# A change to a kernel

A Trainium2 kernel in Tile. Each change is traced through the code before it is run; then its result is given, and at the end why.

## The inputs

From the reference program:

~~~python
D_MODEL = 1024
BATCH = 1
SEQ = 1024
DEPTH = 1
PLE_DIM = 256
D_FF = 2816
CONV_CH = 512
CONV_K = 3
SSM_WIDTH = 512
SSM_GROUP = 16
SSM_GROUPS = SSM_WIDTH // SSM_GROUP
SSM_STATE = 64
ALPHA = (2.0 * DEPTH) ** 0.25
BETA = (8.0 * DEPTH) ** -0.25
LN_EPS = 1e-5
IN_COLS = 3 * CONV_CH + SSM_WIDTH + 2 * D_MODEL
kernel_name = "hybrid_conv_s5_macaron_deepnorm_block"
_first_inputs = setup_inputs
_narrow_inputs = setup_inputs
~~~

The reference program's inputs, by name, type and shape:

~~~text
x: float32 [1, 1024, 1024]
p: float32 [1, 1, 1024, 256]
ffn1_w_in: float32 [1, 1024, 5632]
ffn1_w_out: float32 [1, 2816, 1024]
ln1_g: float32 [1, 1024]
ln1_b: float32 [1, 1024]
mix_w_in: float32 [1, 1024, 4096]
conv_w: float32 [1, 3, 512]
conv_b: float32 [1, 512]
conv_w_out: float32 [1, 512, 1024]
ssm_lam_re: float32 [1, 32, 64]
ssm_lam_im: float32 [1, 32, 64]
ssm_log_step: float32 [1, 32]
ssm_b_re: float32 [1, 32, 64, 16]
ssm_b_im: float32 [1, 32, 64, 16]
ssm_c_re: float32 [1, 32, 16, 64]
ssm_c_im: float32 [1, 32, 16, 64]
ssm_d: float32 [1, 32, 16]
ssm_w_glu: float32 [1, 512, 2048]
mix_w_out: float32 [1, 1024, 1024]
ln2_g: float32 [1, 1024]
ln2_b: float32 [1, 1024]
ffn2_w_in: float32 [1, 1024, 5632]
ffn2_w_out: float32 [1, 2816, 1024]
ln3_g: float32 [1, 1024]
ln3_b: float32 [1, 1024]
ple_w_in: float32 [1, 256, 1024]
ple_w_gate: float32 [1, 1024, 1024]
ln4_g: float32 [1, 1024]
ln4_b: float32 [1, 1024]
~~~

## The kernel

This version passes the check below. Parts that the changes do not touch are left out, as marked.

~~~python
import math
from contextlib import ExitStack
import concourse.bass as bass
import concourse.tile as tile
from concourse import mybir
from concourse.masks import make_identity
F32 = mybir.dt.float32
F32R = mybir.dt.float32r
I32 = mybir.dt.int32
AF = mybir.ActivationFunctionType
ALU = mybir.AluOpType
P = 128
ALPHA = 2.0 ** 0.25
EPS = 1e-5
D = 1024
NT = 8
NK = 8
NFF = 22
MAGIC = 12582912.0
class Block:
    def __init__(self, ctx, tc):
        self.tc, self.nc = tc, tc.nc
        nc = self.nc
        self.bufs = dict(A8=14, Ws=7, Wh=3, Wl=3, H=4, O=4, T=6, E=3, pm=6, pt=2)
        self.sb = ctx.enter_context(tc.tile_pool(name="sb", bufs=1))
        self.ps = ctx.enter_context(tc.tile_pool(name="ps", bufs=1, space=bass.MemoryType.PSUM))
        self.dram = ctx.enter_context(tc.tile_pool(name="dram", bufs=1, space=bass.MemoryType.DRAM))
        self.region = None
        self.ident = self.c("ident", [P, P])
        make_identity(nc, self.ident)
    def open_region(self, name):
        self.close_region()
        self.region = ExitStack()
        self.rp = self.region.enter_context(self.tc.tile_pool(name=name, bufs=1))
    def close_region(self):
        if self.region is not None:
            self.region.close()
        self.region = None
    def r(self, tag, shape, bufs, dt=F32):
        return self.rp.tile(shape, dt, tag=tag, name=tag, bufs=bufs)
    def t(self, tag, shape, dt=F32, name=None):
        return self.sb.tile(shape, dt, tag=tag, name=name or tag, bufs=self.bufs[tag])
    def c(self, name, shape, dt=F32):
        return self.sb.tile(shape, dt, tag=name, name=name, bufs=1)
    def carve(self, tile_):
        used = [0]
        def take(shape, dt=F32):
            n = math.prod(shape[1:])
            v = tile_[0:shape[0], used[0]:used[0] + n]
            used[0] += n
            if dt != F32:
                v = v.bitcast(dt)
            if len(shape) == 3:
                v = v.rearrange("p (a b) -> p a b", b=shape[2])
            elif len(shape) == 4:
                v = v.rearrange("p (a b c) -> p a b c", b=shape[2], c=shape[3])
            return v
        return take
    def pm(self, shape=(P, 512)):
        return self.ps.tile(list(shape), F32, tag="pm", name="pm", bufs=self.bufs["pm"])
    def pt(self, shape=(P, 512)):
        return self.ps.tile(list(shape), F32, tag="pt", name="pt", bufs=self.bufs["pt"])
    def split(self, src, hi, lo, lo_eng=None):
        self.nc.scalar.copy(hi, src)
        (lo_eng or self.nc.vector).tensor_tensor(lo, src, hi.bitcast(F32), ALU.subtract)
    def stage(self, src, after=None):
        st = self.t("Ws", [P, 512])
        if after is not None:
            self.nc.gpsimd.tensor_copy(st[:, 0:1], after)
        self.nc.sync.dma_start(st, src)
        return st
    def split_w(self, st):
        wh, wl = self.t("Wh", [P, 512], F32R), self.t("Wl", [P, 512], F32R)
        self.split(st, wh, wl)
        return wh, wl
    def passes(self, ps, w, x, start):
        for k in range(4):
            sl = slice(k * P, (k + 1) * P)
            for i, (a, b) in enumerate(((0, 0), (0, 1), (1, 0))):
                self.nc.tensor.matmul(ps, w[a][:, sl], x[b](k), start=(start and k == 0 and i == 0),
                                      stop=(k == 3 and i == 2), skip_group_check=not start)
    def project(self, blocks, x, n_b):
        ps = [self.pm(), self.pm()]
        for kb in range(n_b):
            w = self.split_w(self.stage(blocks[kb]))
            for k in range(4):
                sl = slice(k * P, (k + 1) * P)
                for i, (a, b) in enumerate(((0, 0), (0, 1), (1, 0))):
                    for h in range(2):
                        self.nc.tensor.matmul(ps[h], w[a][:, sl], x(kb, h)[b](k),
                                              start=(kb == 0 and k == 0 and i == 0),
                                              stop=(kb == n_b - 1 and k == 3 and i == 2))
        return ps
    def load_row(self, src, hi, lo, after=None):
        for h in range(2):
            sl = slice(h * 512, (h + 1) * 512)
            self.split(self.stage(src[:, sl], after), hi[:, sl], lo[:, sl])
    def out_phase(self, hs, ws, acc, scale, bank, after=None):
        nc = self.nc
        n = len(hs)
        for s in range(NT):
            for dh in range(2):
                ps = bank()
                cols = slice(dh * 512, (dh + 1) * 512)
                for j in range(n):
                    (hh, hl), (wh, wl) = hs[j], ws[j]
                    for i, (a, b) in enumerate(((hh, wh), (hh, wl), (hl, wh))):
                        nc.tensor.matmul(ps, a[:, s * P:(s + 1) * P], b[:, cols],
                                         start=(j == 0 and i == 0), stop=(j == n - 1 and i == 2))
                nc.vector.scalar_tensor_tensor(acc[s][:, cols], ps, scale, acc[s][:, cols],
                                               ALU.mult, ALU.add)
            if after is not None:
                after(s)
    def normalize(self, acc):
        v = self.nc.vector
        def small(name, n, dt=F32):
            return self.sb.tile([P, n], dt, tag=name, name=name, bufs=2)
        st, mv = small("ln_st", 12), small("ln_mv", 2)
        for h in range(2):
            v.bn_stats(st[:, 6 * h:6 * h + 6], acc[:, h * 512:(h + 1) * 512])
        v.bn_aggr(mv, st.rearrange("p (a b) -> p a b", b=6))
        var, hv, y, t = (small(f"ln_{i}", 1) for i in "vhyt")
        v.tensor_scalar(var, mv[:, 1:2], EPS / ALPHA ** 2, None, ALU.add)
        v.tensor_scalar(hv, var, -0.5, None, ALU.mult)
        v.tensor_scalar(t.bitcast(I32), var.bitcast(I32), 1, None, ALU.logical_shift_right)
        v.tensor_scalar(y.bitcast(I32), t.bitcast(I32), -1, 0x5F3759DF, ALU.mult, ALU.add)
        for _ in range(4):
            v.scalar_tensor_tensor(t, y, hv, y, ALU.mult, ALU.mult)
            v.scalar_tensor_tensor(y, t, 1.5, y, ALU.add, ALU.mult)
        v.tensor_scalar(acc, acc, mv[:, 0:1], y, ALU.subtract, ALU.mult)
    def load_gb(self, g, b, name):
        gb = self.c(name, [P, 2, NK])
        self.nc.sync.dma_start(gb[:, 0, :], g)
        self.nc.sync.dma_start(gb[:, 1, :], b)
        return gb
    def features(self, t, gb, half, y):
        nc = self.nc
        ps = self.pt([P, 4, P])
        for k4 in range(4):
            k = half * 4 + k4
            nc.tensor.transpose(ps[:, k4, :], t[:, k * P:(k + 1) * P], self.ident)
        for k4 in range(4):
            k = half * 4 + k4
            nc.scalar.activation(y[:, k4, :], ps[:, k4, :], AF.Identity,
                                 bias=gb[:, 1, k:k + 1], scale=gb[:, 0, k:k + 1])
    def affine(self, acc, g, b):
        gps = self.nc.gpsimd
        for h in range(2):
            sl = slice(h * 512, (h + 1) * 512)
            gb = []
            for v in (g, b):
                tl = self.t("T", [P, 512], name="gb")
                gps.tensor_copy(tl[:, 0:1], acc[0][:, 0:1])
                self.nc.sync.dma_start(tl, v[sl].partition_broadcast(P))
                gb.append(tl)
            for s in range(NT):
                gps.tensor_tensor(acc[s][:, sl], acc[s][:, sl], gb[0], ALU.mult)
                gps.tensor_tensor(acc[s][:, sl], acc[s][:, sl], gb[1], ALU.add)
    def new_op(self, name):
        return self.t("A8", [P, 4, 512], F32R, name=name + "h"), self.t("A8", [P, 4, 512], F32R, name=name + "l")
    @staticmethod
    def op(pair):
        return (lambda k: pair[0][:, k, :]), (lambda k: pair[1][:, k, :])
    def plain_sink(self, blocks, gb):
        def sink(s, t):
            cols = slice((s % 4) * P, (s % 4 + 1) * P)
            for half in range(2):
                y = self.t("T", [P, 4, P])
                self.features(t, gb, half, y)
                hi, lo = blocks[half][s // 4]
                self.split(y, hi[:, :, cols], lo[:, :, cols])
        return sink
    def winograd_sink(self, xs, gb):
        kept = {}
        gps = self.nc.gpsimd
        def put(name, y, s):
            cols = slice((s % 4) * P, (s % 4 + 1) * P)
            hi, lo = xs[name]
            self.split(y, hi[:, :, cols], lo[:, :, cols])
        def sink(s, t):
            if s < 4:
                y = self.t("H", [P, 8, P], name="y")
                kept[s] = y
                for half in range(2):
                    self.features(t, gb, half, y[:, 4 * half:4 * half + 4])
                    put(("11", "21")[half], y[:, 4 * half:4 * half + 4], s)
                return
            b11, b21 = kept[s - 4][:, 0:4], kept[s - 4][:, 4:8]
            b12, b22 = self.t("T", [P, 4, P], name="b12"), self.t("T", [P, 4, P], name="b22")
            t1 = self.t("T", [P, 4, P], name="t1")
            self.features(t, gb, 0, b12)
            gps.tensor_tensor(t1, b12, b11, ALU.subtract)
            put("t1", t1, s)
            self.features(t, gb, 1, b22)
            put("22", b22, s)
            gps.tensor_tensor(b12, b22, b12, ALU.subtract)
            put("t3", b12, s)
            gps.tensor_tensor(t1, b22, t1, ALU.subtract)
            put("t2", t1, s)
            gps.tensor_tensor(t1, b21, t1, ALU.subtract)
            put("t4", t1, s)
        return sink
    def new_xs(self):
        return {n: self.new_op("x" + n) for n in ("11", "21", "t1", "t2", "t3", "22", "t4")}
    def first_operands(self, xT):
        nc = self.nc
        xs = self.new_xs()
        self.open_region("init")
        p = {}
        for n, kh, th in (("11", 0, 0), ("12", 0, 1), ("22", 1, 1), ("21", 1, 0)):
            for j in range(2):
                p[n, j] = self.r("xp", [P, 2, 512], 8)
                nc.sync.dma_start(p[n, j], xT[:, kh, th, 2 * j:2 * j + 2, :])
        def put(n, j, y):
            hi, lo = xs[n]
            self.split(y, hi[:, 2 * j:2 * j + 2], lo[:, 2 * j:2 * j + 2])
        tt = [self.t("H", [P, 2, 512], name="t1") for _ in range(2)]
        for j in range(2):
            put("11", j, p["11", j])
        for j in range(2):
            nc.gpsimd.tensor_tensor(tt[j], p["12", j], p["11", j], ALU.subtract)
            put("t1", j, tt[j])
        for j in range(2):
            nc.vector.tensor_tensor(tt[j], p["22", j], tt[j], ALU.subtract)
            put("t2", j, tt[j])
        for j in range(2):
            nc.gpsimd.tensor_tensor(p["12", j], p["22", j], p["12", j], ALU.subtract)
            put("t3", j, p["12", j])
        for j in range(2):
            put("21", j, p["21", j])
        for j in range(2):
            put("22", j, p["22", j])
        for j in range(2):
            nc.gpsimd.tensor_tensor(tt[j], p["21", j], tt[j], ALU.subtract)
            put("t4", j, tt[j])
        return xs
    def ffn(self, xs, w_in, w_out, acc, after):
        nc = self.nc
        gps, vec = nc.gpsimd, nc.vector
        def products(f):
            a11, a21, a22, a12 = (self.stage(w_in[i][kb]) for i, kb in
                                  ((f, 0), (NFF + f, 0), (NFF + f, 1), (f, 1)))
            b1, b3, b2, b4 = self.pm(), self.pm(), self.pm(), self.pm()
            def prod(ps, a, x, start=True):
                self.passes(ps, self.split_w(a), self.op(xs[x]), start)
            prod(b1, a11, "11")
            u2 = self.t("E", [P, 512], name="u2")
            nc.scalar.copy(u2, b1)
            s = self.t("Ws", [P, 512], name="s")
            gps.tensor_tensor(s, a21, a22, ALU.add)
            prod(b3, s, "t1")
            p5 = self.t("T", [P, 512], name="p5")
            nc.scalar.copy(p5, b3)
            gps.tensor_tensor(s, s, a11, ALU.subtract)
            prod(b2, s, "t2")
            vec.tensor_tensor(u2, b2, u2, ALU.add)
            gps.tensor_tensor(a21, a11, a21, ALU.subtract)
            prod(b4, a21, "t3")
            u3 = self.t("T", [P, 512], name="u3")
            vec.tensor_tensor(u3, b4, u2, ALU.add)
            gps.tensor_tensor(s, a12, s, ALU.subtract)
            prod(b1, a12, "21", start=False)
            g1 = self.t("E", [P, 512], name="g1")
            nc.scalar.activation(g1, b1, AF.Silu)
            prod(b3, s, "22", start=False)
            g2 = self.t("T", [P, 512], name="g2")
            vec.tensor_tensor(g2, b3, u2, ALU.add)
            nc.scalar.activation(g2, g2, AF.Silu)
            prod(b4, a22, "t4", start=False)
            vec.tensor_tensor(u2, b4, u2, ALU.add)
            gps.tensor_tensor(u3, u3, p5, ALU.add)
            vec.tensor_tensor(g1, g1, u2, ALU.mult)
            vec.tensor_tensor(g2, g2, u3, ALU.mult)
            return g1, g2
        def finish(gs):
            hh, hl = self.t("H", [P, D], F32R, name="hh"), self.t("H", [P, D], F32R, name="hl")
            for h in range(2):
                sl = slice(h * 512, (h + 1) * 512)
                self.split(gs[h], hh[:, sl], hl[:, sl])
            return hh, hl
        def load_out(f):
            wh, wl = self.t("O", [P, D], F32R, name="woh"), self.t("O", [P, D], F32R, name="wol")
            self.load_row(w_out[f * P:(f + 1) * P, :], wh, wl)
            return wh, wl
        prev = None
        for c in range(NFF // 2):
            hs, ws = [], []
            for j in range(2):
                f = 2 * c + j
                g = products(f)
                if j == 0 and prev is not None:
                    self.out_phase(*prev, acc, 0.5 / ALPHA, self.pt)
                hs.append(finish(g))
                ws.append(load_out(f))
            prev = (hs, ws)
        self.out_phase(*prev, acc, 0.5 / ALPHA, self.pm, after=after)
    def exp_small(self, out, x, n, tmp):
        nc = self.nc
        v = nc.vector
        xc, k, r, p, ki = (self.r1(f"{tmp}_{i}", [P, n], I32 if i == "ki" else F32)
                           for i in ("xc", "k", "r", "p", "ki"))
        v.tensor_scalar(xc, x, -88.0, 89.0, ALU.max, ALU.min)
        v.tensor_scalar(k, xc, 1.4426950408889634, MAGIC, ALU.mult, ALU.add)
        v.tensor_scalar(k, k, -MAGIC, None, ALU.add)
        v.scalar_tensor_tensor(r, k, -0.693359375, xc, ALU.mult, ALU.add)
        v.scalar_tensor_tensor(r, k, 2.12194440e-4, r, ALU.mult, ALU.add)
        v.tensor_scalar(p, r, 1.0 / 5040, None, ALU.mult)
        for c in (1.0 / 720, 1.0 / 120, 1.0 / 24, 1.0 / 6, 0.5, 1.0):
            v.scalar_tensor_tensor(p, p, c, r, ALU.add, ALU.mult)
        v.tensor_scalar(p, p, 1.0, None, ALU.add)
        v.tensor_scalar(k, k, 127.0, None, ALU.add)
        v.tensor_copy(ki, k)
        v.tensor_scalar(ki, ki, 23, None, ALU.logical_shift_left)
        v.tensor_tensor(out, p, ki.bitcast(F32), ALU.mult)
# ... lines 315 to 352 left out
    def r1(self, name, shape, dt=F32):
        return self.scratch(shape, dt)
    def cmul(self, v, outr, outi, ar, ai, br, bi, t0, t1):
        v.tensor_tensor(outr, ar, br, ALU.mult)
        v.tensor_tensor(t0, ai, bi, ALU.mult)
        v.tensor_tensor(outi, ar, bi, ALU.mult)
        v.tensor_tensor(t1, ai, br, ALU.mult)
        v.tensor_tensor(outr, outr, t0, ALU.subtract)
        v.tensor_tensor(outi, outi, t1, ALU.add)
    def ssm_params(self, prm, dsk):
        nc = self.nc
        v = nc.vector
        G = 16
# ... lines 366 to 413 left out
        v.tensor_tensor(u0, nr, lim, ALU.mult)
        v.tensor_tensor(qi, qi, u0, ALU.subtract)
        v.tensor_tensor(qi, qi, den, ALU.mult)
        self.s_q = (qr, qi)
    def ssm_quarter(self, q, uk, sT, prm):
        nc = self.nc
        gps, vec = nc.gpsimd, nc.vector
        g0 = 4 * q
        gs = slice(g0, g0 + 4)
        pw = [x[:, gs, :] for x in self.s_pw]
        B4 = [P, 4, 8, 16]
        take = self.carve(self.t("E", [P, 512], name="bc"))
        bc = take([P, 4, 64]).rearrange("p a (b c) -> p a b c", c=16)
        nc.sync.dma_start(bc, prm[:, q])
        cc = [bc[:, 2], bc[:, 3]]
        bbt = take([P, 2, 4, 16])
        t0, t1 = self.t("T", [P, 4, 16]), self.t("T", [P, 4, 16])
        self.cmul(gps, bbt[:, 0], bbt[:, 1], bc[:, 0], bc[:, 1],
                  *(x[:, gs].unsqueeze(2).broadcast_to([P, 4, 16]) for x in self.s_q), t0, t1)
        bb = [bbt[:, 0], bbt[:, 1]]
        def outer(dst, x, p0):
            xr, xi = (a.unsqueeze(2).broadcast_to(B4) for a in x)
            pr, pi = (a[:, :, p0:p0 + 8].unsqueeze(3).broadcast_to(B4) for a in pw)
            t0, t1 = self.t("T", B4), self.t("T", B4)
            self.cmul(gps, dst[:, 0], dst[:, 1], pr, pi, xr, xi, t0, t1)
        L = self.r("RR", [P, 2, 4, 8, 16], 3)
        outer(L, bb, 0)
        CP = self.r("RR", [P, 2, 4, 8, 16], 3)
# ... lines 442 to 449 left out
        for ri in range(2):
            gps.memset(bd[ri][0:64, :, 1], 0.0)
            gps.memset(bd[ri][64:128, :, 0], 0.0)
            for h in range(2):
                hp = slice(64 * h, 64 * h + 64)
                nc.scalar.mul(bd[ri][hp, :, h], CP[hp, ri], 1.0 if ri == 0 else -1.0)
        bbd = [self.t("T", [P, 4, 2, 16], name="bbd") for _ in range(2)]
        for ri in range(2):
            gps.memset(bbd[ri], 0.0)
            for h in range(2):
                hp = slice(64 * h, 64 * h + 64)
                nc.scalar.mul(bbd[ri][hp, :, h, :], bb[ri][hp], 1.0 if ri == 0 else -1.0)
                gd = self.dram.tile([8, 16, 240], F32, tag=f"gd{q}", name=f"gd{q}")
        gdv = gd.rearrange("(g h) j r -> (h j) g r", h=2)
        for g2 in range(0, 4, 2):
            gp = self.t("E", [32, 2, 15, 16], name="gp")
            gps.memset(gp[:, :, 0:7, :], 0.0)
            for g in (g2, g2 + 1):
                ps = self.pt([P, 512])[0:32, 0:128]
                lts = [b[:, g].rearrange("p a b -> p (a b)") for b in bbd]
                for ri in range(2):
# ... lines 471 to 483 left out
        z = [self.sb.tile([P, 2, 4, 1], F32, tag="rz", name="rz", bufs=3)]
# ... lines 485 to 488 left out
        while m < P:
# ... lines 490 to 494 left out
            if m < P:
                zn = self.sb.tile([P, 2, 4, 1], F32, tag="rz", name="rz", bufs=3)
                self.cmul(gps, zn[:, 0], zn[:, 1], zr, zi, zr, zi, t0[:, :, 0:1], t1[:, :, 0:1])
                z.append(zn)
        rho = self.t("T", [P, 4, P], name="rho")
        gps.tensor_copy(rho, self.s_rho[:, gs].unsqueeze(2).broadcast_to([P, 4, P]))
        gps.memset(rho[:, :, 0:1], 0.0)
        ub = self.t("O", [P, 8, P], name="ub")
        for h in range(2):
            ps = self.pt([P, 4, P])
            for g in range(4):
                nc.tensor.transpose(ps[:, g, :], uk[:, 4 * h + g].rearrange("p a b -> p (a b)"), self.ident)
            nc.scalar.copy(ub[:, 4 * h:4 * h + 4, :], ps)
        w = []
        for ri in range(2):
            ps = self.pt([P, 4, P])
            for g in range(4):
                for h in range(2):
                    nc.tensor.matmul(ps[64 * h:64 * h + 64, g, :], Bst[:, ri, g, 64 * h:64 * h + 64],
                                     ub[:, 2 * g + h, :], start=True, stop=True)
            w.append(ps)
        e = self.r("RR", [P, 2, 4, P], 3)
# ... lines 517 to 528 left out
        X = self.r("RR", [P, 2, 4, P], 3)
        gps.memset(X[:, :, :, 0:1], 0.0)
        n = P - 1
        ta, tb = self.t("T", [P, 4, P]), self.t("T", [P, 4, P])
        self.cmul(vec, X[:, 0, :, 1:], X[:, 1, :, 1:], vs[:, 0, :, :n], vs[:, 1, :, :n],
                  c[:, :, :n], s[:, :, :n], ta[:, :, :n], tb[:, :, :n])
        sg = self.t("O", [P, 8, 8, 16], name="sg")
        for b in range(2):
            ps = self.pt([P, 2, 256])
            for j in range(2):
                g = 2 * b + j
                for h in range(2):
                    o = ps[:, j, 128 * h:128 * h + 128]
                    nc.tensor.matmul(o, ub[:, 2 * g + h, :], Tm[:, 2 * g + h, :], start=True, stop=False)
                    for ri in range(2):
                        nc.tensor.matmul(o, X[:, ri, g, :], bd[ri][:, g, h].rearrange("p a b -> p (a b)"),
                                         start=False, stop=(ri == 1))
            for j in range(2):
                nc.scalar.activation(
                    sg[:, :, 4 * b + 2 * j:4 * b + 2 * j + 2, :].rearrange("p s g i -> p g s i"),
                    ps[:, j].rearrange("p (g s i) -> p g s i", g=2, s=8), AF.Gelu_apprx_tanh)
        if q < 2:
            st = self.t("A8", [P, 2, D], F32R, name="sT")
            hi, lo = st[:, 0, :], st[:, 1, :]
        else:
            hi, lo = self.t("H", [P, D], F32R, name="sTh"), self.t("H", [P, D], F32R, name="sTl")
        for h in range(2):
            ps = self.pt([P, 4, P])
            for s4 in range(4):
                nc.tensor.transpose(ps[:, s4, :], sg[:, 4 * h + s4].rearrange("p a b -> p (a b)"), self.ident)
            sl = slice(h * 512, (h + 1) * 512)
            pf = ps.rearrange("p a b -> p (a b)")
            self.split(pf, hi[:, sl], lo[:, sl])
        sT.append((hi, lo))
    def mixer(self, xb, a, spill):
# ... lines 564 to 573 left out
        uk = [self.t("H", [P, 8, 8, 16], name=f"uk{i}") for i in range(4)]
        for s in range(NT):
            ps = self.pm()
            cols = slice((s % 4) * P, (s % 4 + 1) * P)
            for k in range(NK):
                w, xx = self.op(wsu[k // 4]), x(k // 4, s // 4)
                for i, (p, q) in enumerate(((0, 0), (0, 1), (1, 0))):
                    nc.tensor.matmul(ps, xx[p](k % 4)[:, cols], w[q](k % 4),
                                     start=(k == 0 and i == 0), stop=(k == NK - 1 and i == 2))
            for q in range(4):
                nc.scalar.copy(uk[q][:, :, 7 - s, :],
                               ps[:, q * P:(q + 1) * P].rearrange("p (g j) -> p g j", j=16))
        self.ssm_params(a["ssm_prm"], a["ssm_dsk"])
        sT, qT, m1d, gs = [], [], [], []
        def conv_tile(ct):
            cc = self.project(a["w_mix"][4 + ct], x, 2)
            v = self.t("O", [P, NT, P], name="v")
            for h in range(2):
                nc.scalar.copy(v[:, 4 * h:4 * h + 4].rearrange("p a b -> p (a b)"), cc[h])
            ch = self.project(a["w_mix"][8 + ct], x, 2)
            for h in range(2):
                vv = v[:, 4 * h:4 * h + 4].rearrange("p a b -> p (a b)")
                nc.vector.tensor_tensor(vv, ch[h], vv, ALU.mult)
            wrap = self.sb.tile([P, 2, P], F32, tag="wrap", name="wrap", bufs=1)
            nc.vector.memset(wrap[:, :, 0:1], 0.0)
            nc.vector.tensor_copy(wrap[:, :, 1:P], v[:, 6:8, 0:P - 1])
            cb = self.project(a["w_mix"][ct], x, 2)
            qt = self.t("A8", [P, 2, D], F32R, name="qT")
            w = [self.cw[:, ct, i:i + 1] for i in range(4)]
            for h in range(2):
                z = self.t("T", [P, 4, P], name="z")
                nc.scalar.activation(z, v[:, 4 * h:4 * h + 4], AF.Identity, bias=w[3], scale=w[2])
                for lag in (1, 2):
                    tap = w[2 - lag]
                    if h == 0:
                        nc.vector.scalar_tensor_tensor(z[:, 0:lag], wrap[:, 2 - lag:2], tap, z[:, 0:lag],
                                                       ALU.mult, ALU.add)
                        nc.vector.scalar_tensor_tensor(z[:, lag:4], v[:, 0:4 - lag], tap, z[:, lag:4],
                                                       ALU.mult, ALU.add)
                    else:
                        nc.vector.scalar_tensor_tensor(z, v[:, 4 - lag:8 - lag], tap, z, ALU.mult, ALU.add)
                zf = z.rearrange("p a b -> p (a b)")
                nc.vector.tensor_tensor(zf, cb[h], zf, ALU.mult)
                self.split(zf, qt[:, 0, halves[h]], qt[:, 1, halves[h]])
            qT.append((qt[:, 0, :], qt[:, 1, :]))
        for ct in range(4):
            conv_tile(ct)
            self.ssm_quarter(ct, uk[ct], sT, a["ssm_bc"])
        for dt in range(8):
            gc = self.project(a["w_mix"][16 + dt], x, 2)
            yc = self.project(a["w_co"][dt], rows(qT), 1)
            md = self.dram.tile([P, D], F32, tag=f"m1_{dt}", name=f"m1_{dt}")
            for h in range(2):
                g = self.t("T", [P, 512], name="gc")
                nc.scalar.activation(g, gc[h], AF.Sigmoid)
                nc.vector.tensor_tensor(g, yc[h], g, ALU.mult)
                nc.sync.dma_start(md[:, halves[h]], g)
            m1d.append(md)
        self.open_region("res2")
        for dt in range(8):
            ps = self.project(a["w_mix"][24 + dt], x, 2)
            g = self.r("acc", [P, D], NT)
            for h in range(2):
                nc.scalar.activation(g[:, halves[h]], ps[h], AF.Sigmoid)
            gs.append(g)
        merged, wout = [], {}
        def out_row(dt, hi, lo):
            self.load_row(a["mix_w_out"][dt * P:(dt + 1) * P, :], hi, lo, after=gs[7][:, 0:1])
            wout[dt] = (hi, lo)
        for dt in range(8):
            ga = self.project(a["w_glu"][dt], rows(sT), 1)
            gb = self.project(a["w_glu"][8 + dt], rows(sT), 1)
            mt = self.t("A8", [P, 2, D], F32R, name="mt")
            for h in range(2):
                m1 = self.stage(m1d[dt][:, halves[h]])
                sg = self.t("T", [P, 512], name="sg")
                nc.scalar.activation(sg, gb[h], AF.Sigmoid)
                nc.vector.tensor_tensor(sg, ga[h], sg, ALU.mult)
                nc.gpsimd.tensor_tensor(sg, sg, gs[dt][:, halves[h]], ALU.mult)
                nc.gpsimd.tensor_tensor(sg, sg, m1, ALU.add)
                self.split(sg, mt[:, 0, halves[h]], mt[:, 1, halves[h]])
            merged.append((mt[:, 0, :], mt[:, 1, :]))
            if dt < 4:
                wt = self.t("A8", [P, 2, D], F32R, name="wt")
                out_row((7, 0, 1, 2)[dt], wt[:, 0, :], wt[:, 1, :])
        acc = []
        for s in range(NT):
            r = self.r("acc", [P, D], NT)
            nc.gpsimd.tensor_copy(r[:, 0:1], merged[s][0][:, 0:1].bitcast(F32))
            nc.sync.dma_start(r, spill[s])
            acc.append(r)
        for tag, dts in (("H", (3, 4)), ("O", (5, 6))):
            for dt in dts:
                out_row(dt, self.t(tag, [P, D], F32R, name="wt"), self.t(tag, [P, D], F32R, name="wt"))
        for chunk in ((7, 0, 1, 2, 3, 4), (5, 6)):
            args = ([merged[i] for i in chunk], [wout[i] for i in chunk], acc, 1.0 / ALPHA, self.pm)
            if chunk[0] == 7:
                self.out_phase(*args)
        return acc, args
    def run(self, a, out):
        nc = self.nc
        xs = self.first_operands(a["xT"])
        self.eye32 = self.c("eye32", [32, 16])
        nc.vector.tensor_tensor(self.eye32, self.ident[0:32, 0:16], self.ident[0:32, 16:32], ALU.add)
        self.cw = self.c("convw", [P, 4, 4])
        nc.sync.dma_start(self.cw, a["convw"])
        gbT = [self.load_gb(a[f"ln{i}_gT"], a[f"ln{i}_bT"], f"gbT{i}") for i in (1, 2, 3)]
        self.open_region("res")
        acc = []
        for s in range(NT):
            r = self.r("acc", [P, D], NT)
            nc.sync.dma_start(r, a["x_tok"][:, s, :])
            acc.append(r)
        def then(acc, make, sink):
            state = {}
            def after(s):
                if s == 0:
                    state["x"] = make()
                    state["sink"] = sink(state["x"])
                self.normalize(acc[s])
                state["sink"](s, acc[s])
            return state, after
        plain = lambda: [[self.new_op("x") for _ in range(2)] for _ in range(2)]
        state, after = then(acc, plain, lambda x: self.plain_sink(x, gbT[0]))
        self.ffn(xs, a["ffn1_w_in"], a["ffn1_w_out"], acc, after)
        self.affine(acc, a["ln1_g"], a["ln1_b"])
        spill = []
        for s in range(NT):
            sp = self.dram.tile([P, D], F32, tag=f"x1_{s}", name=f"x1_{s}")
            nc.sync.dma_start(sp, acc[s])
            spill.append(sp)
        acc, last = self.mixer(state["x"], a, spill)
        state, after = then(acc, self.new_xs, lambda x: self.winograd_sink(x, gbT[1]))
        self.out_phase(*last, after=after)
        self.affine(acc, a["ln2_g"], a["ln2_b"])
        state2, after = then(acc, plain, lambda x: self.plain_sink(x, gbT[2]))
        self.ffn(state["x"], a["ffn2_w_in"], a["ffn2_w_out"], acc, after)
        self.affine(acc, a["ln3_g"], a["ln3_b"])
        xb = state2["x"]
        wg = [[None] * NK for _ in range(2)]
        ops = [self.new_op("wg") for _ in range(2)]
        wp = [self.t("A8", [P, 2, D], F32R, name="wp") for _ in range(2)]
        def load_wg(dh, k, hi, lo):
            self.split(self.stage(a["ple_w_gate"][k * P:(k + 1) * P, dh * 512:(dh + 1) * 512]), hi, lo)
            wg[dh][k] = (hi, lo)
        for k in range(NK):
            load_wg(0, k, ops[k // 4][0][:, k % 4, :], ops[k // 4][1][:, k % 4, :])
        for k in range(2):
            self.load_row(a["ple_w_in"][k * P:(k + 1) * P, :], wp[0][:, k, :], wp[1][:, k, :])
        for k in range(0, NK, 2):
            hi, lo = self.t("H", [P, 2, 512], F32R, name="wgh"), self.t("O", [P, 2, 512], F32R, name="wgl")
            for j in range(2):
                load_wg(1, k + j, hi[:, j, :], lo[:, j, :])
        gb4 = []
        for v in ("ln4_g", "ln4_b"):
            for h in range(2):
                tl = self.t("Ws", [P, 512], name="gb4")
                nc.gpsimd.tensor_copy(tl[:, 0:1], xb[1][1][1][:, 3, 511:512].bitcast(F32))
                nc.sync.dma_start(tl, a[v][h * 512:(h + 1) * 512].partition_broadcast(P))
                gb4.append(tl)
        for s in range(NT):
            cols = slice((s % 4) * P, (s % 4 + 1) * P)
            if s % 2 == 0:
                pp = self.split_w(self.stage(a["pT"][:, s // 2]))
            pcol = lambda k: slice((2 * (s % 2) + k) * P, (2 * (s % 2) + k + 1) * P)
            for dh in range(2):
                sl = slice(dh * 512, (dh + 1) * 512)
# ... lines 741 to 747 left out
                for k in range(2):
                    for i, (p, q) in enumerate(((0, 0), (0, 1), (1, 0))):
                        nc.tensor.matmul(pe, pp[p][:, pcol(k)], wp[q][:, k, sl], start=(k == 0 and i == 0),
                                         stop=(k == 1 and i == 2))
                sg = self.t("T", [P, 512], name="sg")
                nc.scalar.activation(sg, pg, AF.Sigmoid)
                nc.vector.tensor_tensor(sg, pe, sg, ALU.mult)
                nc.vector.scalar_tensor_tensor(acc[s][:, sl], sg, 1.0 / ALPHA, acc[s][:, sl], ALU.mult, ALU.add)
            self.normalize(acc[s])
            for dh in range(2):
                sl = slice(dh * 512, (dh + 1) * 512)
                nc.vector.tensor_tensor(acc[s][:, sl], acc[s][:, sl], gb4[dh], ALU.mult)
                nc.vector.tensor_tensor(acc[s][:, sl], acc[s][:, sl], gb4[2 + dh], ALU.add)
                nc.sync.dma_start(out[:, s, sl], acc[s][:, sl])
        self.close_region()
_LAYOUT = [
    "x_tok", "xT", "pT", "ffn1_w_in", "ffn1_w_out", "w_mix", "w_su", "convw", "w_co", "ssm_prm", "ssm_bc", "ssm_dsk",
    "w_glu", "mix_w_out", "ffn2_w_in", "ffn2_w_out", "ple_w_in", "ple_w_gate",
    "ln1_g", "ln1_b", "ln2_g", "ln2_b", "ln3_g", "ln3_b", "ln4_g", "ln4_b",
    "ln1_gT", "ln1_bT", "ln2_gT", "ln2_bT", "ln3_gT", "ln3_bT",
]
def lay_out(np, i):
    def blocks(w):
        k, n = w.shape
        return w.reshape(k // 512, 4, P, n // P, P).transpose(3, 0, 2, 1, 4).reshape(n // P, k // 512, P, 512)
# ... lines 773 to 803 left out
def kernel(**inputs):
# ... lines 805 to 809 left out
    aps = {n: nc.dram_tensor(f"in_{n}", v.shape, mybir.dt.from_np(v.dtype), kind="ExternalInput").ap()
           for n, v in data.items()}
    out = nc.dram_tensor("out_0", (P, NT, D), F32, kind="ExternalOutput").ap()
# ... lines 813 to 817 left out
~~~

## The check

Each version is built for the chip and then run in the instruction-level simulator with its race detector on. The run must end, and the outputs must be finite and agree with the reference within bounds. A version can fail by a data race, a semaphore race, a deadlock, NaN or inf, wrong values, a read of memory that it has not written, or a refusal by the build. The simulator fills memory that was never written with NaN and refuses most reads of bytes that still belong to an earlier tile. Tile gives a tile its slot at its first write; tiles of one tag take their slots in the order in which the code first writes them, while other ready work may be reordered; a deadlock over slots is found when the kernel is built.

## Change 1, to the kernel above

~~~diff
--- before.py
+++ after.py
@@ -63,10 +63,8 @@
     def split(self, src, hi, lo, lo_eng=None):
         self.nc.scalar.copy(hi, src)
         (lo_eng or self.nc.vector).tensor_tensor(lo, src, hi.bitcast(F32), ALU.subtract)
-    def stage(self, src, after=None):
+    def stage(self, src):
         st = self.t("Ws", [P, 512])
-        if after is not None:
-            self.nc.gpsimd.tensor_copy(st[:, 0:1], after)
         self.nc.sync.dma_start(st, src)
         return st
     def split_w(self, st):
@@ -91,10 +89,10 @@
                                               start=(kb == 0 and k == 0 and i == 0),
                                               stop=(kb == n_b - 1 and k == 3 and i == 2))
         return ps
-    def load_row(self, src, hi, lo, after=None):
+    def load_row(self, src, hi, lo):
         for h in range(2):
             sl = slice(h * 512, (h + 1) * 512)
-            self.split(self.stage(src[:, sl], after), hi[:, sl], lo[:, sl])
+            self.split(self.stage(src[:, sl]), hi[:, sl], lo[:, sl])
     def out_phase(self, hs, ws, acc, scale, bank, after=None):
         nc = self.nc
         n = len(hs)
@@ -124,10 +122,11 @@
         v.tensor_scalar(hv, var, -0.5, None, ALU.mult)
         v.tensor_scalar(t.bitcast(I32), var.bitcast(I32), 1, None, ALU.logical_shift_right)
         v.tensor_scalar(y.bitcast(I32), t.bitcast(I32), -1, 0x5F3759DF, ALU.mult, ALU.add)
-        for _ in range(4):
+        for _ in range(3):
             v.scalar_tensor_tensor(t, y, hv, y, ALU.mult, ALU.mult)
             v.scalar_tensor_tensor(y, t, 1.5, y, ALU.add, ALU.mult)
-        v.tensor_scalar(acc, acc, mv[:, 0:1], y, ALU.subtract, ALU.mult)
+        v.scalar_tensor_tensor(t, mv[:, 0:1], -1.0, y, ALU.mult, ALU.mult)
+        self.nc.scalar.activation(acc, acc, AF.Identity, bias=t, scale=y)
     def load_gb(self, g, b, name):
         gb = self.c(name, [P, 2, NK])
         self.nc.sync.dma_start(gb[:, 0, :], g)
@@ -150,7 +149,6 @@
             gb = []
             for v in (g, b):
                 tl = self.t("T", [P, 512], name="gb")
-                gps.tensor_copy(tl[:, 0:1], acc[0][:, 0:1])
                 self.nc.sync.dma_start(tl, v[sl].partition_broadcast(P))
                 gb.append(tl)
             for s in range(NT):
@@ -168,7 +166,7 @@
                 y = self.t("T", [P, 4, P])
                 self.features(t, gb, half, y)
                 hi, lo = blocks[half][s // 4]
-                self.split(y, hi[:, :, cols], lo[:, :, cols])
+                self.split(y, hi[:, :, cols], lo[:, :, cols], self.nc.gpsimd)
         return sink
     def winograd_sink(self, xs, gb):
         kept = {}
@@ -202,44 +200,52 @@
         return sink
     def new_xs(self):
         return {n: self.new_op("x" + n) for n in ("11", "21", "t1", "t2", "t3", "22", "t4")}
-    def first_operands(self, xT):
+    def first_operands(self, xT, w_in):
         nc = self.nc
         xs = self.new_xs()
         self.open_region("init")
-        p = {}
-        for n, kh, th in (("11", 0, 0), ("12", 0, 1), ("22", 1, 1), ("21", 1, 0)):
+        p, w = {}, {}
+        for item in ("11", (0, 0), "21", (0, 1), "12", (NFF, 0), (NFF, 1), "22"):
+            if isinstance(item, tuple):
+                w[item] = self.stage(w_in[item[0]][item[1]])
+                continue
+            kh, th = int(item[0]) - 1, int(item[1]) - 1
             for j in range(2):
-                p[n, j] = self.r("xp", [P, 2, 512], 8)
-                nc.sync.dma_start(p[n, j], xT[:, kh, th, 2 * j:2 * j + 2, :])
+                p[item, j] = self.r("xp", [P, 2, 512], 8)
+                nc.sync.dma_start(p[item, j], xT[:, kh, th, 2 * j:2 * j + 2, :])
         def put(n, j, y):
             hi, lo = xs[n]
             self.split(y, hi[:, 2 * j:2 * j + 2], lo[:, 2 * j:2 * j + 2])
         tt = [self.t("H", [P, 2, 512], name="t1") for _ in range(2)]
+        eng = (nc.vector, nc.gpsimd)
         for j in range(2):
             put("11", j, p["11", j])
         for j in range(2):
-            nc.gpsimd.tensor_tensor(tt[j], p["12", j], p["11", j], ALU.subtract)
+            put("21", j, p["21", j])
+        for j in range(2):
+            eng[j].tensor_tensor(tt[j], p["12", j], p["11", j], ALU.subtract)
             put("t1", j, tt[j])
         for j in range(2):
-            nc.vector.tensor_tensor(tt[j], p["22", j], tt[j], ALU.subtract)
+            eng[j].tensor_tensor(tt[j], p["22", j], tt[j], ALU.subtract)
             put("t2", j, tt[j])
         for j in range(2):
-            nc.gpsimd.tensor_tensor(p["12", j], p["22", j], p["12", j], ALU.subtract)
+            eng[j].tensor_tensor(p["12", j], p["22", j], p["12", j], ALU.subtract)
             put("t3", j, p["12", j])
-        for j in range(2):
-            put("21", j, p["21", j])
         for j in range(2):
             put("22", j, p["22", j])
         for j in range(2):
-            nc.gpsimd.tensor_tensor(tt[j], p["21", j], tt[j], ALU.subtract)
+            eng[j].tensor_tensor(tt[j], p["21", j], tt[j], ALU.subtract)
             put("t4", j, tt[j])
-        return xs
-    def ffn(self, xs, w_in, w_out, acc, after):
+        return xs, [w[0, 0], w[NFF, 0], w[NFF, 1], w[0, 1]]
+    def ffn(self, xs, w_in, w_out, acc, before_out, after, staged=None):
         nc = self.nc
         gps, vec = nc.gpsimd, nc.vector
         def products(f):
-            a11, a21, a22, a12 = (self.stage(w_in[i][kb]) for i, kb in
-                                  ((f, 0), (NFF + f, 0), (NFF + f, 1), (f, 1)))
+            if f == 0 and staged is not None:
+                a11, a21, a22, a12 = staged
+            else:
+                a11, a21, a22, a12 = (self.stage(w_in[i][kb]) for i, kb in
+                                      ((f, 0), (NFF + f, 0), (NFF + f, 1), (f, 1)))
             b1, b3, b2, b4 = self.pm(), self.pm(), self.pm(), self.pm()
             def prod(ps, a, x, start=True):
                 self.passes(ps, self.split_w(a), self.op(xs[x]), start)
@@ -292,6 +298,8 @@
                     self.out_phase(*prev, acc, 0.5 / ALPHA, self.pt)
                 hs.append(finish(g))
                 ws.append(load_out(f))
+                if f == 0:
+                    acc = before_out()
             prev = (hs, ws)
         self.out_phase(*prev, acc, 0.5 / ALPHA, self.pm, after=after)
     def exp_small(self, out, x, n, tmp):
@@ -415,14 +423,15 @@
         v.tensor_tensor(qi, qi, u0, ALU.subtract)
         v.tensor_tensor(qi, qi, den, ALU.mult)
         self.s_q = (qr, qi)
-    def ssm_quarter(self, q, uk, sT, prm):
+    def ssm_quarter(self, q, ub, sT, prm):
         nc = self.nc
         gps, vec = nc.gpsimd, nc.vector
         g0 = 4 * q
         gs = slice(g0, g0 + 4)
         pw = [x[:, gs, :] for x in self.s_pw]
         B4 = [P, 4, 8, 16]
-        take = self.carve(self.t("E", [P, 512], name="bc"))
+        et = self.t("E", [P, 512], name="bc")
+        take = self.carve(et)
         bc = take([P, 4, 64]).rearrange("p a (b c) -> p a b c", c=16)
         nc.sync.dma_start(bc, prm[:, q])
         cc = [bc[:, 2], bc[:, 3]]
@@ -459,7 +468,7 @@
             for h in range(2):
                 hp = slice(64 * h, 64 * h + 64)
                 nc.scalar.mul(bbd[ri][hp, :, h, :], bb[ri][hp], 1.0 if ri == 0 else -1.0)
-                gd = self.dram.tile([8, 16, 240], F32, tag=f"gd{q}", name=f"gd{q}")
+        gd = self.dram.tile([8, 16, 240], F32, tag=f"gd{q}", name=f"gd{q}")
         gdv = gd.rearrange("(g h) j r -> (h j) g r", h=2)
         for g2 in range(0, 4, 2):
             gp = self.t("E", [32, 2, 15, 16], name="gp")
@@ -499,12 +508,6 @@
         rho = self.t("T", [P, 4, P], name="rho")
         gps.tensor_copy(rho, self.s_rho[:, gs].unsqueeze(2).broadcast_to([P, 4, P]))
         gps.memset(rho[:, :, 0:1], 0.0)
-        ub = self.t("O", [P, 8, P], name="ub")
-        for h in range(2):
-            ps = self.pt([P, 4, P])
-            for g in range(4):
-                nc.tensor.transpose(ps[:, g, :], uk[:, 4 * h + g].rearrange("p a b -> p (a b)"), self.ident)
-            nc.scalar.copy(ub[:, 4 * h:4 * h + 4, :], ps)
         w = []
         for ri in range(2):
             ps = self.pt([P, 4, P])
@@ -551,7 +554,7 @@
             st = self.t("A8", [P, 2, D], F32R, name="sT")
             hi, lo = st[:, 0, :], st[:, 1, :]
         else:
-            hi, lo = self.t("H", [P, D], F32R, name="sTh"), self.t("H", [P, D], F32R, name="sTl")
+            hi, lo = self.t("O", [P, D], F32R, name="sTh"), self.t("O", [P, D], F32R, name="sTl")
         for h in range(2):
             ps = self.pt([P, 4, P])
             for s4 in range(4):
@@ -583,11 +586,19 @@
             for q in range(4):
                 nc.scalar.copy(uk[q][:, :, 7 - s, :],
                                ps[:, q * P:(q + 1) * P].rearrange("p (g j) -> p g j", j=16))
+        ub = []
+        for q in range(4):
+            ub.append(self.t("O", [P, 8, P], name="ub"))
+            for h in range(2):
+                ps = self.pt([P, 4, P])
+                for g in range(4):
+                    nc.tensor.transpose(ps[:, g, :], uk[q][:, 4 * h + g].rearrange("p a b -> p (a b)"), self.ident)
+                nc.scalar.copy(ub[q][:, 4 * h:4 * h + 4, :], ps)
         self.ssm_params(a["ssm_prm"], a["ssm_dsk"])
         sT, qT, m1d, gs = [], [], [], []
         def conv_tile(ct):
             cc = self.project(a["w_mix"][4 + ct], x, 2)
-            v = self.t("O", [P, NT, P], name="v")
+            v = self.t("H", [P, NT, P], name="v")
             for h in range(2):
                 nc.scalar.copy(v[:, 4 * h:4 * h + 4].rearrange("p a b -> p (a b)"), cc[h])
             ch = self.project(a["w_mix"][8 + ct], x, 2)
@@ -601,7 +612,7 @@
             qt = self.t("A8", [P, 2, D], F32R, name="qT")
             w = [self.cw[:, ct, i:i + 1] for i in range(4)]
             for h in range(2):
-                z = self.t("T", [P, 4, P], name="z")
+                z = self.t("H", [P, 4, P], name="z")
                 nc.scalar.activation(z, v[:, 4 * h:4 * h + 4], AF.Identity, bias=w[3], scale=w[2])
                 for lag in (1, 2):
                     tap = w[2 - lag]
@@ -618,13 +629,14 @@
             qT.append((qt[:, 0, :], qt[:, 1, :]))
         for ct in range(4):
             conv_tile(ct)
-            self.ssm_quarter(ct, uk[ct], sT, a["ssm_bc"])
+        for q in range(4):
+            self.ssm_quarter(q, ub[q], sT, a["ssm_bc"])
         for dt in range(8):
             gc = self.project(a["w_mix"][16 + dt], x, 2)
             yc = self.project(a["w_co"][dt], rows(qT), 1)
             md = self.dram.tile([P, D], F32, tag=f"m1_{dt}", name=f"m1_{dt}")
             for h in range(2):
-                g = self.t("T", [P, 512], name="gc")
+                g = self.t("H", [P, 512], name="gc")
                 nc.scalar.activation(g, gc[h], AF.Sigmoid)
                 nc.vector.tensor_tensor(g, yc[h], g, ALU.mult)
                 nc.sync.dma_start(md[:, halves[h]], g)
@@ -638,7 +650,7 @@
             gs.append(g)
         merged, wout = [], {}
         def out_row(dt, hi, lo):
-            self.load_row(a["mix_w_out"][dt * P:(dt + 1) * P, :], hi, lo, after=gs[7][:, 0:1])
+            self.load_row(a["mix_w_out"][dt * P:(dt + 1) * P, :], hi, lo)
             wout[dt] = (hi, lo)
         for dt in range(8):
             ga = self.project(a["w_glu"][dt], rows(sT), 1)
@@ -646,7 +658,7 @@
             mt = self.t("A8", [P, 2, D], F32R, name="mt")
             for h in range(2):
                 m1 = self.stage(m1d[dt][:, halves[h]])
-                sg = self.t("T", [P, 512], name="sg")
+                sg = self.t("H", [P, 512], name="sg")
                 nc.scalar.activation(sg, gb[h], AF.Sigmoid)
                 nc.vector.tensor_tensor(sg, ga[h], sg, ALU.mult)
                 nc.gpsimd.tensor_tensor(sg, sg, gs[dt][:, halves[h]], ALU.mult)
@@ -655,35 +667,37 @@
             merged.append((mt[:, 0, :], mt[:, 1, :]))
             if dt < 4:
                 wt = self.t("A8", [P, 2, D], F32R, name="wt")
-                out_row((7, 0, 1, 2)[dt], wt[:, 0, :], wt[:, 1, :])
+                out_row((6, 0, 1, 2)[dt], wt[:, 0, :], wt[:, 1, :])
         acc = []
         for s in range(NT):
             r = self.r("acc", [P, D], NT)
-            nc.gpsimd.tensor_copy(r[:, 0:1], merged[s][0][:, 0:1].bitcast(F32))
             nc.sync.dma_start(r, spill[s])
             acc.append(r)
-        for tag, dts in (("H", (3, 4)), ("O", (5, 6))):
+        for tag, dts in (("H", (3, 7)), ("O", (4, 5))):
             for dt in dts:
                 out_row(dt, self.t(tag, [P, D], F32R, name="wt"), self.t(tag, [P, D], F32R, name="wt"))
-        for chunk in ((7, 0, 1, 2, 3, 4), (5, 6)):
+        for chunk in ((6, 0, 1, 2, 3, 7), (4, 5)):
             args = ([merged[i] for i in chunk], [wout[i] for i in chunk], acc, 1.0 / ALPHA, self.pm)
-            if chunk[0] == 7:
+            if len(chunk) == 6:
                 self.out_phase(*args)
         return acc, args
     def run(self, a, out):
         nc = self.nc
-        xs = self.first_operands(a["xT"])
-        self.eye32 = self.c("eye32", [32, 16])
-        nc.vector.tensor_tensor(self.eye32, self.ident[0:32, 0:16], self.ident[0:32, 16:32], ALU.add)
-        self.cw = self.c("convw", [P, 4, 4])
-        nc.sync.dma_start(self.cw, a["convw"])
-        gbT = [self.load_gb(a[f"ln{i}_gT"], a[f"ln{i}_bT"], f"gbT{i}") for i in (1, 2, 3)]
-        self.open_region("res")
-        acc = []
-        for s in range(NT):
-            r = self.r("acc", [P, D], NT)
-            nc.sync.dma_start(r, a["x_tok"][:, s, :])
-            acc.append(r)
+        xs, staged = self.first_operands(a["xT"], a["ffn1_w_in"])
+        gbT, acc = [], []
+        def start():
+            self.open_region("res")
+            for s in range(NT):
+                r = self.r("acc", [P, D], NT)
+                nc.sync.dma_start(r, a["x_tok"][:, s, :])
+                acc.append(r)
+            self.eye32 = self.c("eye32", [32, 16])
+            nc.vector.tensor_tensor(self.eye32, self.ident[0:32, 0:16], self.ident[0:32, 16:32], ALU.add)
+            self.cw = self.c("convw", [P, 4, 4])
+            nc.sync.dma_start(self.cw, a["convw"])
+            for i in (1, 2, 3):
+                gbT.append(self.load_gb(a[f"ln{i}_gT"], a[f"ln{i}_bT"], f"gbT{i}"))
+            return acc
         def then(acc, make, sink):
             state = {}
             def after(s):
@@ -695,20 +709,22 @@
             return state, after
         plain = lambda: [[self.new_op("x") for _ in range(2)] for _ in range(2)]
         state, after = then(acc, plain, lambda x: self.plain_sink(x, gbT[0]))
-        self.ffn(xs, a["ffn1_w_in"], a["ffn1_w_out"], acc, after)
+        self.ffn(xs, a["ffn1_w_in"], a["ffn1_w_out"], acc, start, after, staged)
         self.affine(acc, a["ln1_g"], a["ln1_b"])
         spill = []
         for s in range(NT):
             sp = self.dram.tile([P, D], F32, tag=f"x1_{s}", name=f"x1_{s}")
             nc.sync.dma_start(sp, acc[s])
             spill.append(sp)
-        acc, last = self.mixer(state["x"], a, spill)
-        state, after = then(acc, self.new_xs, lambda x: self.winograd_sink(x, gbT[1]))
+        acc2, last = self.mixer(state["x"], a, spill)
+        state, after = then(acc2, self.new_xs, lambda x: self.winograd_sink(x, gbT[1]))
         self.out_phase(*last, after=after)
-        self.affine(acc, a["ln2_g"], a["ln2_b"])
-        state2, after = then(acc, plain, lambda x: self.plain_sink(x, gbT[2]))
-        self.ffn(state["x"], a["ffn2_w_in"], a["ffn2_w_out"], acc, after)
-        self.affine(acc, a["ln3_g"], a["ln3_b"])
+        state2, after = then(acc2, plain, lambda x: self.plain_sink(x, gbT[2]))
+        def residual():
+            self.affine(acc2, a["ln2_g"], a["ln2_b"])
+            return acc2
+        self.ffn(state["x"], a["ffn2_w_in"], a["ffn2_w_out"], acc2, residual, after)
+        self.affine(acc2, a["ln3_g"], a["ln3_b"])
         xb = state2["x"]
         wg = [[None] * NK for _ in range(2)]
         ops = [self.new_op("wg") for _ in range(2)]
@@ -728,7 +744,6 @@
         for v in ("ln4_g", "ln4_b"):
             for h in range(2):
                 tl = self.t("Ws", [P, 512], name="gb4")
-                nc.gpsimd.tensor_copy(tl[:, 0:1], xb[1][1][1][:, 3, 511:512].bitcast(F32))
                 nc.sync.dma_start(tl, a[v][h * 512:(h + 1) * 512].partition_broadcast(P))
                 gb4.append(tl)
         for s in range(NT):
@@ -752,13 +767,13 @@
                 sg = self.t("T", [P, 512], name="sg")
                 nc.scalar.activation(sg, pg, AF.Sigmoid)
                 nc.vector.tensor_tensor(sg, pe, sg, ALU.mult)
-                nc.vector.scalar_tensor_tensor(acc[s][:, sl], sg, 1.0 / ALPHA, acc[s][:, sl], ALU.mult, ALU.add)
-            self.normalize(acc[s])
+                nc.vector.scalar_tensor_tensor(acc2[s][:, sl], sg, 1.0 / ALPHA, acc2[s][:, sl], ALU.mult, ALU.add)
+            self.normalize(acc2[s])
             for dh in range(2):
                 sl = slice(dh * 512, (dh + 1) * 512)
-                nc.vector.tensor_tensor(acc[s][:, sl], acc[s][:, sl], gb4[dh], ALU.mult)
-                nc.vector.tensor_tensor(acc[s][:, sl], acc[s][:, sl], gb4[2 + dh], ALU.add)
-                nc.sync.dma_start(out[:, s, sl], acc[s][:, sl])
+                nc.vector.tensor_tensor(acc2[s][:, sl], acc2[s][:, sl], gb4[dh], ALU.mult)
+                nc.vector.tensor_tensor(acc2[s][:, sl], acc2[s][:, sl], gb4[2 + dh], ALU.add)
+                nc.sync.dma_start(out[:, s, sl], acc2[s][:, sl])
         self.close_region()
 _LAYOUT = [
     "x_tok", "xT", "pT", "ffn1_w_in", "ffn1_w_out", "w_mix", "w_su", "convw", "w_co", "ssm_prm", "ssm_bc", "ssm_dsk",
~~~

### Trace

1. Hunks in order.
- `stage`, `load_row`, `affine`, `out_row`, the `acc` reload, `gb4`: the GpSimd one-column gating copies go.
- `normalize`: three Newton trips; the last step moves to ScalarE with bias `t`, scale `y`.
- `plain_sink`: the `lo` subtract moves to GpSimd.
- `first_operands`: four Ws tiles are staged early; engines alternate by `j`.
- `ffn`: `staged` serves f=0; `before_out()` runs after `load_out(0)`.
- `ssm_quarter`: takes `ub`; `gd` is dedented; `sTh`/`sTl` move from H to O.
- `mixer`: four `ub` tiles (O) are made up front; `v` moves O to H; `z`, `gc`, `sg` move T to H; all conv tiles come before all quarters; `wout` indices are permuted.
- `run`: `start` and `residual` closures; `acc2` renames `acc`.

2. `normalize`. `t = (mean * -1) * y`, then the activation gives `y*acc + t`, which is `(acc - mean) * y`. Bias and scale are [P,1] fp32 SBUF pointers, which ACTIVATE accepts. The magic seed is off by about 3.4e-2. Three trips give about 1.8e-3, 5e-6, then fp32 rounding, so the values hold. `t` is written by VectorE before ScalarE reads it.

3. `plain_sink`. `y`, `hi`, `lo` are all SBUF, so the PSUM ban on GpSimd is not touched. The new element is a GpSimd output of dtype F32R; the Trainium skill does not say whether that is allowed. This stays an open risk of refusal. The split that reads `pf` from PSUM keeps VectorE.

4. `first_operands`. "11" gives (0,0), "21" gives (1,0), "12" gives (0,1), "22" gives (1,1), as in the old table. Eight `xp` tiles fill 8 slots. The returned order `w[0,0], w[NFF,0], w[NFF,1], w[0,1]` matches `a11, a21, a22, a12`. `tt = x12-x11`, then `x22-tt`, then `x21-tt`; `p["12"]` is overwritten after t1 reads it. Ws holds 4 staged tiles plus `s`, 5 of 7. `load_out(0)` adds two, 7 of 7.

5. `start`. It runs after `load_out(0)`. The first `out_phase` is at c=1, j=0, so `acc` is filled by then. The `then` closure holds the same list, and `gbT[0]` is looked up only at `after(0)`. `residual` applies the ln2 affine at f=0 of ffn2: after the sinks read the normalised `acc2`, and before the first accumulation. The arithmetic order is kept.

6. `affine` without its gate: does a T tile wait on itself? The `gb` tiles are first written in code order after the earlier T tiles. In ffn1 those are the sink's `y` tiles, freed by their splits, which need nothing from `gb`. In ffn2 they are `p5`, `u3`, `g2` of f=0, freed by `finish`. Four `gb` tiles then fit in 6 slots, and their readers need only `acc2`.

7. Tag H in the mixer (4 slots). `uk0..3` are freed by the new transposes, which need `ub` slots; the `woh`/`wol` tiles of ffn1 are freed by its last `out_phase`. Per conv tile, `v`, `z`, `z` is 3 of 4, and each is released inside `conv_tile`. `gc` is released by its DMA to `md`, `sg` by its split. The two H `wt` pairs come after the last `sg` and fill 4 slots.

8. Tag O in the mixer (4 slots). First-write order: `ub0, ub1, ub2, ub3` take all four. Then `sg` of q=0 is tile five (`sg = self.t("O", [P, 8, 8, 16], name="sg")`). Does a slot come free? The readers of `ub0` are the `w` matmuls and `nc.tensor.matmul(o, ub[:, 2 * g + h, :], Tm[...])` for b=0 and b=1. The first write of `sg` is the Gelu of b=0. It needs the release of `ub0`, hence the b=1 matmuls. Those write a second `pt` tile, and pt has 2 slots. In order the pt tiles are `w[0]`, `w[1]`, `ps(b=0)`, `ps(b=1)`. The readers of `w` sit in lines 517 to 528, left out. `X` is made from `vs` before the `sg` loop, and `sg` does not exist yet at those lines, so the readers of `w` have no data dependence on it, and likely no slot wait that leads to it. Both banks come free, b=0 and b=1 each get one, the b=1 matmuls run without the b=0 Gelu, and `ub0` is released. Quarter 0 closes: `sg0` takes the slot of `ub0`.

9. Remaining quarters.
- q=0: `st` is A8; the transposes read `sg0` and release it. Live: `ub1, ub2, ub3`, one free.
- q=1: `sg1` takes the free slot; `ub1` and `sg1` are released. Live: `ub2, ub3`.
- q=2: `sg2` takes one. `hi` and `lo` need two more while `sg2` is still read at h=1. One is free and `ub2` has been released, so live are `ub3, sg2, sTh2, sTl2`, 4 of 4. After the transposes `sg2` goes.
- q=3: live `ub3, sTh2, sTl2`; `sg3` takes the fourth. `ub3` is released after its matmuls, so `sTh3` gets that slot. `sTl3` needs a slot with `sTh2, sTl2, sg3, sTh3` live. `sTh2` and `sTl2` stay until the `w_glu` projections, which need `sT[3]`. So `sTl3` must take the slot of `sg3`.

10. Does `sg3` get released without `sTl3`? Its readers are the transposes of h=0 and h=1, into two pt tiles. The h=0 tile is held until `tensor_tensor(lo, src, hi...)` runs, and that is the first write of `sTl3`. The h=1 tile needs the other bank. The earlier pt tiles `ps(b=0)` and `ps(b=1)` are released by the Gelus, which have written `sg3`. Both banks are therefore available, the h=1 transposes run, and `sg3` is released. `sTl3` gets its slot with no margin. This holds only if no unprinted pt tile is still live there.

11. End of mixer. The O `wt` pairs for 4 and 5 wait for all four `sT` tiles, released after the glu of dt=7; their staged Ws tiles hold 4 slots meanwhile, first written after every `m1`. A8 count: x holds 8, `qT` 4, `sT` 2, 14 of 14. By the glu loop x and `qT` are gone: 2 `sT`, 8 `mt`, 4 `wt`, again 14. `wout` keys 6,0,1,2,3,7,4,5 cover both chunks. The reload `r` of s waits for `gs[s]`, whose last reader is the glu of dt=s. `out_row` stages in the loop wait on A8 slots freed before the loop.

12. `gb4` ungated: four Ws tiles stay live, leaving 3 for the `pT` stages, each released by `split_w`. Earlier `load_wg` stages come first in write order. H slots were already [P, D], so no tag grows.

13. Weighing. No certain fault appears in the printed lines. The riskiest new access is the first write of `sTl3` in tag O; it is closed by `ps = self.pt([P, 4, P])` giving h=1 the second bank, so that `sg3` is released. The first write of `sg0` rests on the same two banks. A build deadlock from this zero margin, or from pt and RR use in the unprinted lines, ranks first among the risks, and refusal of the GpSimd F32R output second. The forecast is a narrow pass.

Verdict before the run: it passes the check (chance of passing: 56 in 100).

### Result

The version passed the check.

## Why change 1 passed

A near version deadlocked:

~~~text
DeadlockException: Deadlock detected!
Tile wrap_6601 (needed by I-6602, InstMemset from kernel.py::609) is waiting for a slot of tag 'wrap' (without tag= or offset=, a tile's tag is its name) of pool 'sb' (bufs=1); all of that tag's slots are held by wrap_6078.
Tile gp_6240 (needed by I-6241, InstMemset from kernel.py::477) is waiting for a slot of tag 'E' of pool 'sb' (bufs=3); all of that tag's slots are held by bc_6160, gp_6223, prm_5827.
Tile v_6011 (needed by I-6012, InstTensorCopy from kernel.py::603) is waiting for a slot of tag 'H' of pool 'sb' (bufs=4); all of that tag's slots are held by uk0_5590, uk1_5591, uk2_5592, uk3_5593.
[cut]
~~~

From that version to this one (the hunks that bear on the fault; 12 others are left out):

~~~diff
--- before.py
+++ after.py
@@ -427,5 +424,5 @@
         v.tensor_tensor(qi, qi, den, ALU.mult)
         self.s_q = (qr, qi)
-    def ssm_quarter(self, q, uk, sT, prm):
+    def ssm_quarter(self, q, ub, sT, prm):
         nc = self.nc
         gps, vec = nc.gpsimd, nc.vector
@@ -511,10 +509,4 @@
         gps.tensor_copy(rho, self.s_rho[:, gs].unsqueeze(2).broadcast_to([P, 4, P]))
         gps.memset(rho[:, :, 0:1], 0.0)
-        ub = self.t("O", [P, 8, P], name="ub")
-        for h in range(2):
-            ps = self.pt([P, 4, P])
-            for g in range(4):
-                nc.tensor.transpose(ps[:, g, :], uk[:, 4 * h + g].rearrange("p a b -> p (a b)"), self.ident)
-            nc.scalar.copy(ub[:, 4 * h:4 * h + 4, :], ps)
         w = []
         for ri in range(2):
@@ -595,4 +587,12 @@
                 nc.scalar.copy(uk[q][:, :, 7 - s, :],
                                ps[:, q * P:(q + 1) * P].rearrange("p (g j) -> p g j", j=16))
+        ub = []
+        for q in range(4):
+            ub.append(self.t("O", [P, 8, P], name="ub"))
+            for h in range(2):
+                ps = self.pt([P, 4, P])
+                for g in range(4):
+                    nc.tensor.transpose(ps[:, g, :], uk[q][:, 4 * h + g].rearrange("p a b -> p (a b)"), self.ident)
+                nc.scalar.copy(ub[q][:, 4 * h:4 * h + 4, :], ps)
         self.ssm_params(a["ssm_prm"], a["ssm_dsk"])
         sT, qT, m1d, gs = [], [], [], []
@@ -630,5 +630,6 @@
         for ct in range(4):
             conv_tile(ct)
-            self.ssm_quarter(ct, uk[ct], sT, a["ssm_bc"])
+        for q in range(4):
+            self.ssm_quarter(q, ub[q], sT, a["ssm_bc"])
         for dt in range(8):
             gc = self.project(a["w_mix"][16 + dt], x, 2)
~~~

The rule comes from the check's text and the slot counts in the code: a tile takes its slot at its first write, in code order within its tag, so a holder must be releasable without the waiting tile. The exposed place is tag H (`H=4`), which now carries `v` while `uk` is four H tiles.

In the near version `v` was already in H, but the transposes that read `uk` stood inside `ssm_quarter`, called after `conv_tile(ct)`. The message shows `v_6011` waiting for 'H' with `uk0_5590` to `uk3_5593` holding all four slots. The `wrap` wait is likely downstream of `v`. The `gp` wait may be a link of the cycle, because the quarter's `pt` tiles for `gp` come before those of the `uk` transposes in code order. The message is cut, so the closing edge of the cycle is not shown. The kernel before the change had the same `uk` tiles and late transposes, and was protected by `v` being in O.

This version hoists the loop `ub.append(self.t("O", [P, 8, P], name="ub"))` with its transposes of `uk[q]` ahead of `conv_tile`. All four `uk` tiles are released before `v` is first written, needing only O and `pt` slots.

The pressure moves to O (`O=4`). At q=3, `sTh2, sTl2, sg3, sTh3` hold it, and `sTl3` waits for `sg3`. With `pt=2` the h=1 transposes get the second bank and release `sg3`. GpSimd's F32R output on the chip: not run.

The trace in hindsight. Step 7 decided it: `uk0..3` are freed by the hoisted transposes before `v` needs H. Steps 8 to 10 closed the zero margin in O.

Step 6 is wrong in one detail: `finish` frees only `g2` among the T tiles of f=0. The last readers of `p5` and `u3` are `gps.tensor_tensor(u3, u3, p5, ALU.add)` and `vec.tensor_tensor(g2, g2, u3, ALU.mult)`, both in `products`. All three are still freed without `gb`, so its conclusion stands.

Steps 8 and 10 rested on left-out lines for the readers of `w` and other `pt` tiles, as they said. Step 11's "x holds 8" follows from the printed `plain`, but its total "14 of 14" rested on the left-out start of `mixer`, where `wsu` is made; its tag is not printed. The result settles the slot doubts on O, `pt` and RR, and that the build accepts the GpSimd F32R output of step 3; that output on the chip is not run.

To carry over. When a change moves a tile to another tag or hoists a block, list that tag's first writes in code order with the live holders at each, and check that some holder's last reader is reachable without the waiting tile, including through the PSUM slots it needs.
